# A change to a kernel

A Trainium2 kernel in Tile. Each change is traced through the code before it is run; then its result is given, and at the end why.

## The inputs

From the reference program:

~~~python
D_MODEL = 1024
BATCH = 1
SEQ = 1024
DEPTH = 1
DEC_BATCH = 8
DEC_SEQ = 1
PAST_LEN = 4096
PAGE_SIZE = 128
POOL_WINDOWS = (2, 4, 8, 16)
POOL_GROUPS = len(POOL_WINDOWS)
POOL_GROUP_WIDTH = 128
POOL_WIDTH = POOL_GROUPS * POOL_GROUP_WIDTH
POOL_BUF = max(POOL_WINDOWS) - 1
N_HEADS = 8
N_KV_HEADS = 2
HEAD_DIM = 64
GROUP = N_HEADS // N_KV_HEADS
Q_WIDTH = N_HEADS * HEAD_DIM
KV_WIDTH = N_KV_HEADS * HEAD_DIM
WINDOW = 128
BLOCK = WINDOW
D_FF = ((8 * D_MODEL + 3 * 256 - 1) // (3 * 256)) * 256
IN_WIDTH = POOL_WIDTH + Q_WIDTH + 2 * KV_WIDTH + 2 * D_MODEL
EPS = 1e-6
NEG = -1e30
kernel_name = "gated_pool_swa_hybrid_step"
_drawn_inputs = setup_inputs
def setup_inputs(seed: int = 0) -> dict:
    key = jax.random.key(seed)
    ks = jax.random.split(key, 20)
    w_buf = min(WINDOW, PAST_LEN)
    f32 = jnp.float32
    def nrm(k, shape, scale):
        return jax.random.normal(k, shape, f32) * scale
    return {
        "x_prompt": nrm(ks[0], (BATCH, SEQ, D_MODEL), 1.0),
        "x_sample": nrm(ks[1], (DEC_BATCH, DEC_SEQ, D_MODEL), 1.0),
        "cache_k": nrm(ks[2], (DEPTH, DEC_BATCH, w_buf, N_KV_HEADS, HEAD_DIM), 1.0),
        "cache_v": nrm(ks[3], (DEPTH, DEC_BATCH, w_buf, N_KV_HEADS, HEAD_DIM), 1.0),
        "state_pool": nrm(ks[4], (DEPTH, DEC_BATCH, POOL_BUF, POOL_WIDTH), 1.0),
        "norm1": 1.0 + nrm(ks[5], (DEPTH, D_MODEL), 0.05),
        "w_in": nrm(ks[6], (DEPTH, D_MODEL, IN_WIDTH), D_MODEL ** -0.5),
        "q_norm": 1.0 + nrm(ks[7], (DEPTH, HEAD_DIM), 0.05),
        "k_norm": 1.0 + nrm(ks[8], (DEPTH, HEAD_DIM), 0.05),
        "sinks": nrm(ks[9], (DEPTH, N_HEADS), 0.5),
        "pool_mix_w": nrm(ks[10], (DEPTH, POOL_GROUPS, POOL_GROUP_WIDTH, POOL_GROUP_WIDTH), POOL_GROUP_WIDTH ** -0.5),
        "pool_scale": 1.0 + nrm(ks[11], (DEPTH, POOL_WIDTH), 0.1),
        "w_pool_proj": nrm(ks[12], (DEPTH, POOL_WIDTH, D_MODEL), POOL_WIDTH ** -0.5),
        "w_attn_proj": nrm(ks[13], (DEPTH, Q_WIDTH, D_MODEL), Q_WIDTH ** -0.5),
        "w_out": nrm(ks[14], (DEPTH, D_MODEL, D_MODEL), D_MODEL ** -0.5),
        "norm2": 1.0 + nrm(ks[15], (DEPTH, D_MODEL), 0.05),
        "w_gate": nrm(ks[16], (DEPTH, D_MODEL, D_FF), D_MODEL ** -0.5),
        "w_up": nrm(ks[17], (DEPTH, D_MODEL, D_FF), D_MODEL ** -0.5),
        "w_down": nrm(ks[18], (DEPTH, D_FF, D_MODEL), D_FF ** -0.5),
    }
def setup_inputs(seed=0):
    import zlib
    import numpy as np
    out = dict(_drawn_inputs(seed))
    spreads = {}
    factors = {'q_norm': 8.0, 'sinks': 31.828}
    for name, (base, spread) in spreads.items():
        noise = np.random.default_rng([zlib.crc32(name.encode()), seed]).standard_normal(out[name].shape)
        drawn = base * np.exp(spread * noise) if base else spread * noise
        out[name] = __import__('jax').numpy.asarray(drawn.astype(out[name].dtype))
    for name, factor in factors.items():
        out[name] = (out[name] * factor).astype(out[name].dtype)
    return out
~~~

## The kernel

This version passes the check below. Parts that the changes do not touch are left out, as marked.

~~~python
from contextlib import ExitStack
import concourse.bass as bass
import concourse.tile as tile
from concourse import mybir
from concourse.masks import make_identity
F32 = mybir.dt.float32
F32R = mybir.dt.float32r
I32 = mybir.dt.int32
AF = mybir.ActivationFunctionType
ALU = mybir.AluOpType
AX = mybir.AxisListType
PSUM = bass.MemoryType.PSUM
DRAM = bass.MemoryType.DRAM
P = 128
NS = 8
SEQ = 1024
NT = NS + SEQ
KD = 8
D_FF = 2816
NF = D_FF // P
NEG = -1e30
EPS = 1e-6
CH = ((0, 264), (264, 384), (648, 384))
CB = ((0, 1), (2, 3, 4), (5, 6, 7))
_TC = dict(schedule_with_timeline_sim=True)
GROUPS = ((0, 6), (6, 12), (12, 18), (18, 22))
def hybrid_step(tc, x_prompt, x_sample, cache_k, cache_v, state_pool, norm1, w_in, q_norm, k_norm, sinks,
# ... lines 28 to 31 left out
    V, A, G, T, SP = nc.vector, nc.scalar, nc.gpsimd, nc.tensor, nc.sync
    def pool(name, bufs=1, side="left", **kw):
        es = ExitStack()
        p = es.enter_context(tc.tile_pool(name=name, bufs=bufs, side=side, reuse_waits="tile", **kw))
        return p, es
    def psum_pool(name, bufs):
        es = ExitStack()
        p = es.enter_context(tc.tile_pool(name=name, bufs=bufs, space=PSUM, reuse_waits="tile"))
        return p, es
    const, const_es = pool("const")
    wp, wp_es = pool("wp")
    tmp, tmp_es = pool("tmp", bufs=4)
    scr, scr_es = pool("scr", space=DRAM)
    def t512(name):
        return tmp.tile([P, 512], F32, tag="t512", name=name)
    warm = const.tile([P, 1], F32, name="warm")
    V.memset(warm, 1.0)
    A.activation(warm, warm, AF.Square)
    ident = const.tile([P, P], F32, name="ident")
    make_identity(nc, ident)
    ones = const.tile([P, P], F32, name="ones")
    G.memset(ones, 1.0)
    bones = const.tile([P, P], F32, name="bones")
# ... lines 55 to 57 left out
    mask = const.tile([P, 256], F32, name="mask")
    G.memset(mask, 0.0)
    G.affine_select(out=mask, in_=mask, pattern=[[1, 256]], base=0, channel_multiplier=-1,
                    compare_op=ALU.is_ge, fill=NEG)
    G.affine_select(out=mask, in_=mask, pattern=[[-1, 256]], base=128, channel_multiplier=1,
                    compare_op=ALU.is_ge, fill=NEG)
    mask0 = const.tile([P, 256], F32, name="mask0")
    G.tensor_copy(mask0, mask)
    G.memset(mask0[:, 0:128], NEG)
    icnt = const.tile([P, 16], F32, name="icnt")
    for i in range(16):
        G.memset(icnt[:, i:i + 1], 1.0 / (i + 1))
    bm64 = const.tile([64, 8], F32, name="bm64")
    G.memset(bm64, 1.0)
    G.affine_select(out=bm64, in_=bm64, pattern=[[-8, 8]], base=0, channel_multiplier=1,
                    compare_op=ALU.is_ge, fill=0.0)
    G.affine_select(out=bm64, in_=bm64, pattern=[[8, 8]], base=7, channel_multiplier=-1,
                    compare_op=ALU.is_ge, fill=0.0)
    sinkb = const.tile([P, 8], F32, name="sinkb")
    knb = const.tile([P, 64], F32, name="knb")
    sink64 = const.tile([64, 1], F32, name="sink64")
    def late_vectors():
        SP.dma_start(sinkb, sinks.broadcast_to([P, 8]))
        SP.dma_start(knb, k_norm.broadcast_to([P, 64]))
        for b in range(8):
            SP.dma_start(sink64[8 * b:8 * b + 8, :], sinks.rearrange("o h -> h o"))
    cols = const.tile([P, 22], F32, name="cols")
# ... lines 85 to 87 left out
    knc = cols[:, 21:22]
    qn8 = const.tile([P, 1], F32, name="qn8")
    rq = const.tile([P, 8, 2, 4], F32, name="rq")
    ssq = const.tile([P, 8, 2, 4], F32, name="ssq")
    qks = const.tile([P, 5, NS], F32, name="qks")
    vst = const.tile([NS, P], F32, name="vst")
    def rsqrt(y, v, n, parts, e):
        a = const.tile([P, 40], F32, tag="rs_a", bufs=2, name="rs_a")[:parts, :n]
        e.tensor_scalar(y.bitcast(I32), v.bitcast(I32), -0.5, 1597463007.0, op0=ALU.mult, op1=ALU.add)
        for _ in range(3):
# ... lines 98 to 105 left out
    def rstd_of(ss, n, inv, name, parts=P, e=G):
        v = const.tile([P, 40], F32, tag="rs_v", bufs=2, name="rs_v")[:parts, :n]
        y = const.tile([P, 40], F32, tag="rs_y", bufs=3, name=name)[:parts, :n]
        V.tensor_scalar(v, ss, inv, EPS, op0=ALU.mult, op1=ALU.add)
        rsqrt(y, v, n, parts, e)
        return y
    def wsplit(raw, nk, e=V, p=None, bufs=5):
        hi = (p or wp).tile([P, 4, P], F32R, tag="whi", bufs=bufs, name="whi")[:, :nk]
        lo = (p or wp).tile([P, 4, P], F32R, tag="wlo", bufs=bufs, name="wlo")[:, :nk]
        A.copy(hi, raw)
        e.tensor_sub(lo, raw, hi.bitcast(F32))
        return hi, lo
    def wraw(nk=4):
        return wp.tile([P, 4, P], F32, tag="wraw", bufs=3, name="wraw")[:, :nk]
    def wload(view, k0, k1, c0, e=V):
        us = []
        for k in range(k0, k1, 4):
            n = min(4, k1 - k)
            raw = wraw(n)
            SP.dma_start(raw, view[:, k:k + n, c0:c0 + P])
            us.append((n,) + wsplit(raw, n, e))
        return [(hi[:, i], lo[:, i]) for n, hi, lo in us for i in range(n)]
    def wload_q(j, e=V, p=None, bufs=5):
        us = []
        for k in range(0, 8, 4):
            raw = wraw()
            for half in range(2):
                c0 = 512 + 64 * (j + 4 * half)
                SP.dma_start(raw[:, :, 64 * half:64 * half + 64], win_v[:, k:k + 4, c0:c0 + 64])
            us.append(wsplit(raw, 4, e, p, bufs))
        return [(hi[:, i], lo[:, i]) for hi, lo in us for i in range(4)]
    def wload_attn(c0):
        raw = wraw()
        for half in range(2):
            SP.dma_start(raw[64 * half:64 * half + 64], wap_v[half][:, :, c0:c0 + P])
        hi, lo = wsplit(raw, 4)
        return [(hi[:, i], lo[:, i]) for i in range(4)]
    def mm(ps, ws, rhs):
        n = len(ws)
        for k, (wh, wl) in enumerate(ws):
# ... lines 146 to 148 left out
            T.matmul(ps, lhsT=wl, rhs=xh, start=False, stop=(k == n - 1))
    def split(hi, lo, src, e=V):
        A.copy(hi, src)
        e.tensor_sub(lo, src, hi.bitcast(F32))
    win_v = w_in[0].rearrange("(k p) c -> p k c", p=P)
# ... lines 154 to 159 left out
    xscr = scr.tile([P, KD, NT], F32, name="xscr")
# ... lines 161 to 164 left out
    pend = []
    def defer(fn, n=1):
        pend.append([n, fn])
    def tick():
        for e in list(pend):
            e[0] -= 1
            if e[0] <= 0:
                pend.remove(e)
                e[1]()
    def flush():
        while pend:
            tick()
    u1, u1_es = pool("u1", bufs=28)
    def unit(p, name, dt=F32):
        return p.tile([P, NT], dt, tag="u", name=name)
    ps1, ps1_es = psum_pool("ps1", 8)
    def bank(name):
        return ps1.tile([P, 512], F32, tag="ps", name=name)
    hTh = [unit(u1, f"hTh{k}", F32R) for k in range(KD)]
    hTl = [unit(u1, f"hTl{k}", F32R) for k in range(KD)]
    QTh, QTl = [], []
    bcp, bcp_es = pool("bcp", side="right")
    bc1 = unit(bcp, "bc1")
    t0p, t0p_es = pool("t0p", side="right")
    kvp, kvp_es = pool("kv", side="right")
    Kh = kvp.tile([P, P + SEQ], F32R, name="Kh")
    Kl = kvp.tile([P, P + SEQ], F32R, name="Kl")
    Vh = kvp.tile([P, 8, 192], F32R, name="Vh")
    Vl = kvp.tile([P, 8, 192], F32R, name="Vl")
    st, st_es = pool("st", side="right")
    def vectors(r0, r1):
        rows = t512("rows")
        srcs = [(norm1, 0, 8), (norm2, 8, 8), (pool_scale, 16, 4)]
        for src, r, n in srcs:
            if r0 <= r < r1:
                SP.dma_start(rows[r - r0:r - r0 + n, :P], src.rearrange("o (r c) -> (o r) c", c=P))
        for half in range(2):
            for src, r in ((q_norm, 20), (k_norm, 21)):
                if r0 <= r < r1:
                    SP.dma_start(rows[r - r0:r - r0 + 1, half * 64:half * 64 + 64], src)
        pc = bank("pc")
        T.transpose(pc[:, :r1 - r0], rows[:r1 - r0, :P], ident[:r1 - r0, :r1 - r0])
        V.tensor_copy(cols[:, r0:r1], pc[:, :r1 - r0])
    def vectors2():
        vectors(8, 22)
        V.tensor_scalar(qn8, cols[:, 20:21], 0.125, None, op0=ALU.mult)
        for t in (Kh, Kl):
            G.memset(t[:, 0:P].bitcast(F32), 0.0)
        for t in (Vh, Vl):
            G.memset(t[:, :, 64:128].bitcast(F32), 0.0)
    def norm_load(c):
        tiles = []
        if c == 0:
            xt = st.tile([NS, 1024], F32, name="xs")
            SP.dma_start(xt, x_sample[:, 0])
            tiles.append((NS, 0, xt))
        for i, b in enumerate(CB[c]):
            xt = unit(u1, "xr")
            for q in range(2):
                SP.dma_start(xt[:, 512 * q:512 * q + 512], x_prompt[0, b * P:(b + 1) * P, 512 * q:512 * q + 512])
            tiles.append((P, (NS if c == 0 else 0) + P * i, xt))
        return tiles
    def norm_stats(c, tiles):
        nt = len(tiles)
        ss = const.tile([P, 4], F32, tag="ss", bufs=2, name="ss")
        if c == 0:
            V.memset(ss, 1.0)
        for i, (n, off, xt) in enumerate(tiles):
            junk = unit(u1, "junk")
            if i % 2:
                A.activation(junk[:n, :1024], xt[:n, :1024], AF.Square, accum_out=ss[:n, i:i + 1])
            else:
                V.tensor_tensor_reduce(junk[:n, :1024], xt[:n, :1024], xt[:n, :1024], op0=ALU.mult, op1=ALU.add,
                                       scale=1.0, scalar=0.0, accum_out=ss[:n, i:i + 1])
        return rstd_of(ss[:, :nt], nt, 1.0 / 1024, "rstd1")
    def norm_turn(c, tiles):
        c0, N = CH[c]
        for k in range(KD):
            pt = bank("pt")
            for n, off, xt in tiles:
                T.transpose(pt[:, off:off + n], xt[:n, k * P:(k + 1) * P], ident[:n, :n])
            hi, lo = hTh[k][:, c0:c0 + N], hTl[k][:, c0:c0 + N]
            A.activation(hi, pt[:, :N], AF.Copy, scale=g1[k])
            V.scalar_tensor_tensor(lo, pt[:, :N], g1[k], hi.bitcast(F32), ALU.mult, ALU.subtract)
            xT = st.tile([P, 384], F32, tag="xT", bufs=8, name="xT")[:, :N]
            A.copy(xT, pt[:, :N])
            SP.dma_start(xscr[:, k, c0:c0 + N], xT)
    def norm_bc(c, tiles, rstd):
        c0, N = CH[c]
        pb = bank("pb")
        for i, (n, off, xt) in enumerate(tiles):
            dg = t512("dg")
            V.tensor_scalar(dg[:n, :n], ident[:n, :n], rstd[:n, i:i + 1], None, op0=ALU.mult)
            T.matmul(pb[:, off:off + n], lhsT=ones[:n, :], rhs=dg[:n, :n], start=True, stop=True)
        A.copy(bc1[:, c0:c0 + N], pb[:, :N])
    def bc_of(c):
        return bc1[:, CH[c][0]:CH[c][0] + CH[c][1]]
    def rhs_of(hi, lo, c):
        c0, N = CH[c]
        return lambda k: (hi[k][:, c0:c0 + N], lo[k][:, c0:c0 + N])
    def group(ws, hi, lo, c, ps):
        ps = ps[:, :CH[c][1]]
        mm(ps, ws, rhs_of(hi, lo, c))
        return ps
    def do_k(ws, c):
        N, nb, o = CH[c][1], len(CB[c]), (NS if c == 0 else 0)
        b0 = CB[c][0]
        ps = group(ws, hTh, hTl, c, bank("pk"))
        def rest():
# ... lines 274 to 277 left out
            def token_major():
# ... lines 279 to 283 left out
                ss = const.tile([P, 8], F32, tag="kss", bufs=2, name="kss")[:, :2 * nb]
# ... lines 285 to 295 left out
                def back():
                    pt2 = bank("pk2")[:, :nb * P]
                    for i in range(nb):
                        T.transpose(pt2[:, i * P:(i + 1) * P], kt[:, i * P:(i + 1) * P], ident)
                    sl = slice(P + b0 * P, P + (b0 + nb) * P)
                    A.activation(Kh[:, sl], pt2, AF.Copy, scale=knc)
                    V.scalar_tensor_tensor(Kl[:, sl], pt2, knc, Kh[:, sl].bitcast(F32), ALU.mult, ALU.subtract)
                defer(back, 3)
            tick()
            defer(token_major)
        return rest
    def do_v(ws, c):
        N, nb, o = CH[c][1], len(CB[c]), (NS if c == 0 else 0)
        b0 = CB[c][0]
        ps = group(ws, hTh, hTl, c, bank("pv"))
        def rest():
            vr = t512("vr")[:, :N]
            V.tensor_mul(vr, ps, bc_of(c))
            def token_major():
                pt = bank("pvt")
                for i in range(nb):
                    T.transpose(pt[:, i * P:(i + 1) * P], vr[:, o + i * P:o + (i + 1) * P], ident)
                if c == 0:
                    T.transpose(pt[:NS, 384:512], vr[:, :NS], ident)
                pv = pt[:, :nb * P].rearrange("p (b c) -> p b c", c=P)
                for kv in range(2):
                    A.copy(Vh[:, b0:b0 + nb, 128 * kv:128 * kv + 64], pv[:, :, 64 * kv:64 * kv + 64])
                for kv in range(2):
                    dst = slice(128 * kv, 128 * kv + 64)
                    V.tensor_sub(Vl[:, b0:b0 + nb, dst], pv[:, :, 64 * kv:64 * kv + 64],
                                 Vh[:, b0:b0 + nb, dst].bitcast(F32))
                if c == 0:
                    V.tensor_copy(vst, pt[:NS, 384:512])
                    SP.dma_start(new_v_sample[0, :, 127].rearrange("b h d -> b (h d)"), vst)
                if CB[c][-1] == 7:
                    nv = t512("nv")[:, :P]
                    V.tensor_copy(nv, pt[:, (nb - 1) * P:nb * P])
                    SP.dma_start(new_v_prompt[0, 0].rearrange("t h d -> t (h d)"), nv)
            tick()
            defer(token_major)
        return rest
    def do_q(ws, c, j, bank):
        c0, N = CH[c]
        nb, o, b0 = len(CB[c]), (NS if c == 0 else 0), CB[c][0]
        if c == 0:
            QTh.append(unit(u1, f"QTh{j}", F32R))
            QTl.append(unit(u1, f"QTl{j}", F32R))
        ps = group(ws, hTh, hTl, c, bank("pq"))
        def rest():
            qr = t512("qr")[:, :N]
            V.tensor_mul(qr, ps, bc_of(c))
            hi = QTh[j][:, c0:c0 + N]
            A.activation(hi, qr, AF.Copy, scale=qn8)
            sq = t512("qsq")[:, :N]
            A.activation(sq, qr, AF.Square)
            V.scalar_tensor_tensor(QTl[j][:, c0:c0 + N], qr, qn8, hi.bitcast(F32), ALU.mult, ALU.subtract)
            if c == 0:
                V.tensor_copy(qks[:, j], qr[:, :NS])
            def stats():
                pt = bank("pqt")[:, :nb * P]
                for i in range(nb):
                    T.transpose(pt[:, i * P:(i + 1) * P], sq[:, o + i * P:o + (i + 1) * P], ident)
                V.reduce_sum(ssq[:, b0:b0 + nb, :, j], pt.rearrange("p (b g d) -> p b g d", g=2, d=64), axis=AX.X)
                if j == 3:
                    r = rstd_of(ssq[:, b0:b0 + nb].rearrange("p b g j -> p (b g j)"), nb * 8, 1.0 / 64, "rstdq")
                    V.tensor_copy(rq[:, b0:b0 + nb].rearrange("p b g j -> p (b g j)"), r)
            tick()
            defer(stats)
        return rest
    vectors(0, 8)
    tl = [norm_load(0)]
    wk = wload(win_v, 0, 8, 1024, G)
    tl.append(norm_load(1))
    wv = wload(win_v, 0, 8, 1152, G)
    norm_turn(0, tl[0])
    rs = [norm_stats(0, tl[0])]
    rk = do_k(wk, 0)
    norm_turn(1, tl[1])
    vectors2()
    wq = wload_q(0, G, st, 2)
    tl.append(norm_load(2))
    norm_bc(0, tl[0], rs[0])
    rk()
    rs.append(norm_stats(1, tl[1]))
    do_v(wv, 0)()
    do_q(wq, 0, 0, bank)()
    late_vectors()
    rk = do_k(wk, 1)
    norm_turn(2, tl[2])
    norm_bc(1, tl[1], rs[1])
    rk()
    rs.append(norm_stats(2, tl[2]))
    do_v(wv, 1)()
    do_q(wq, 1, 0, bank)()
    rk = do_k(wk, 2)
    norm_bc(2, tl[2], rs[2])
    rk()
    do_v(wv, 2)()
    do_q(wq, 2, 0, bank)()
    for j in range(1, 3):
        wq = wload_q(j)
        for c in range(3):
            do_q(wq, c, j, bank)()
    flush()
    st_es.close()
    ps1_es.close()
    at, at_es = pool("at", bufs=2, side="right")
    ps2, ps2_es = psum_pool("ps2", 1)
    u = [unit(u1, f"uu{g}") for g in range(4)]
    def ptile(tag, name):
        return ps2.tile([P, 512], F32, tag=tag, bufs=2, name=name)
    tm = [unit(t0p, "t0")]
    class Att:
        pass
    def att_scores(b, kv):
        q0 = NS + P * b
        d0 = 64 * kv
        mk = mask if b else mask0
        a = Att()
        a.pr = pr = at.tile([P, 4, 256], F32, tag="p", bufs=3, name="pr")
        mx = at.tile([P, 4], F32, tag="mx", bufs=3, name="mx")
        nm = at.tile([P, 4], F32, tag="nm", bufs=3, name="nm")
        dn = at.tile([P, 4], F32, tag="dn", bufs=3, name="dn")
        es = at.tile([P, 4], F32, tag="es", bufs=3, name="es")
        kh = Kh[d0:d0 + 64, P * b:P * b + 256]
        kl = Kl[d0:d0 + 64, P * b:P * b + 256]
        for jp in range(2):
            s = ptile("s", "s")
            for jj in range(2):
                j = 2 * jp + jj
                sv = s[:, 256 * jj:256 * jj + 256]
                qh = QTh[j][d0:d0 + 64, q0:q0 + P]
                ql = QTl[j][d0:d0 + 64, q0:q0 + P]
                T.matmul(sv, lhsT=qh, rhs=kh, start=True, stop=False)
                T.matmul(sv, lhsT=qh, rhs=kl, start=False, stop=False)
                T.matmul(sv, lhsT=ql, rhs=kh, start=False, stop=True)
                V.tensor_tensor_reduce(pr[:, j], sv, mk, op0=ALU.add, op1=ALU.max,
                                       scale=rq[:, b, kv, j:j + 1], scalar=sinkb[:, 4 * kv + j:4 * kv + j + 1],
                                       accum_out=mx[:, j:j + 1])
        V.tensor_scalar(nm, mx, -1.0, None, op0=ALU.mult)
        V.tensor_sub(es, sinkb[:, 4 * kv:4 * kv + 4], mx)
        for j in range(4):
            A.activation(pr[:, j], pr[:, j], AF.Exp, bias=nm[:, j:j + 1], accum_out=dn[:, j:j + 1])
        A.activation(es, es, AF.Exp)
        V.tensor_add(dn, dn, es)
        V.reciprocal(dn, dn)
        for j in range(4):
            a.ins = G.tensor_scalar(pr[:, j], pr[:, j], dn[:, j:j + 1], None, op0=ALU.mult)
        return a
    def att_transpose(b, kv, a):
        a.ph, a.pl = {}, {}
        for hf in ((0, 1) if b else (1,)):
            pt = ptile("t", "pt")
            for j in range(4):
                T.transpose(pt[:, P * j:P * j + P], a.pr[:, j, P * hf:P * hf + P], ident)
            a.ph[hf] = at.tile([P, 512], F32R, tag="ph", bufs=3, name="ph")
            a.pl[hf] = at.tile([P, 512], F32R, tag="pl", bufs=3, name="pl")
            split(a.ph[hf], a.pl[hf], pt)
    py = [None]
    def att_values(b, kv, a):
        q0 = NS + P * b
        d0 = 64 * kv
        halves = (0, 1) if b else (1,)
        if kv == 0:
            py[0] = ptile("y", "py")
        i, n = 0, 3 * len(halves)
        for hf in halves:
            vh = Vh[:, b - 1 + hf, d0:d0 + P]
            vl = Vl[:, b - 1 + hf, d0:d0 + P]
            for lh, rh in ((vh, a.ph), (vh, a.pl), (vl, a.ph)):
                T.matmul(py[0], lhsT=lh, rhs=rh[hf], start=(kv == 0 and i == 0), stop=(kv == 1 and i == n - 1))
                i += 1
        if kv == 1:
            for j in range(4):
                A.copy(QTh[j][:, q0:q0 + P], py[0][:, P * j:P * j + P])
            for j in range(4):
                V.tensor_sub(QTl[j][:, q0:q0 + P], py[0][:, P * j:P * j + P], QTh[j][:, q0:q0 + P].bitcast(F32))
    sums = const.tile([P, 4, 8], F32, name="sums")
    def pool_state():
        sm = t512("sps")
        SP.dma_start(sm[:120], state_pool[0].rearrange("b t c -> (b t) c"))
        pt = ptile("t", "pts")
        for g in range(4):
            T.transpose(pt[:, 120 * g:120 * g + 120], sm[:120, P * g:P * g + P], ident[:120, :120])
        stT = pt[:, 0:480].rearrange("p (g b t) -> p g b t", g=4, b=8)
        for g in range(4):
            V.reduce_sum(sums[:, g], stT[:, g, :, 16 - (2 << g):15], axis=AX.X)
    def u_group(g, c):
        c0, N = CH[c]
        if c == 0:
            wu_[0] = wload(win_v, 0, 8, P * g)
        ps = group(wu_[0], hTh, hTl, c, ptile("mm", "pu"))
        V.tensor_mul(u[g][:, c0:c0 + N], ps, bc_of(c))
        tick()
    wu_ = [None]
    def pool_means(g):
        w = 2 << g
        ug = u[g]
        po = bank3("po")
        T.transpose(po[:15, 0:P], ug[:, NT - 15:NT], ident)
        T.transpose(po[:NS, P:2 * P], ug[:, 0:NS], ident)
        ob = t512("ob")
        V.tensor_copy(ob[:15, 0:P], po[:15, 0:P])
        V.tensor_copy(ob[:NS, P:2 * P], po[:NS, P:2 * P])
        SP.dma_start(new_pool_prompt[0, 0, :, P * g:P * g + P], ob[:15, 0:P])
        SP.dma_start(new_pool_sample[0, :, 14, P * g:P * g + P], ob[:NS, P:2 * P])
        V.tensor_add(sums[:, g], sums[:, g], ug[:, 0:NS])
        src = ug[:, NS:NT]
        sw = [unit(u2, "sw")[:, :SEQ] for _ in range(min(2, g + 1))]
        for i in range(g + 1):
            d = 1 << i
            dst = sw[i % 2]
            V.tensor_add(dst[:, d:], src[:, d:], src[:, :SEQ - d])
            V.tensor_copy(dst[:, :d], src[:, :d])
            src = dst
        out = ug[:, NS:NT]
        hd = const.tile([P, 16], F32, tag="hd", bufs=2, name="hd")[:, :w]
        V.tensor_mul(hd, src[:, :w], icnt[:, :w])
        V.tensor_sub(hd, hd, out[:, :w])
        V.scalar_tensor_tensor(out, src, 1.0 / w, out, ALU.mult, ALU.subtract)
        V.tensor_copy(out[:, :w], hd)
        V.scalar_tensor_tensor(ug[:, 0:NS], sums[:, g], 1.0 / w, ug[:, 0:NS], ALU.mult, ALU.subtract)
        Eh.append(unit(u2, "Eh", F32R))
        El.append(unit(u2, "El", F32R))
        for c0, N in CH:
            split(Eh[g][:, c0:c0 + N], El[g][:, c0:c0 + N], ug[:, c0:c0 + N])
    def sample_attention():
        sm = at.tile([P, 40], F32, tag="sm", bufs=1, name="sqs")
# ... lines 524 to 565 left out
        mx = at.tile([64, 4], F32, tag="smx", bufs=1, name="smx")
# ... lines 567 to 574 left out
        z = at.tile([64, 8], F32, tag="sz", bufs=1, name="sz")
# ... lines 576 to 595 left out
        yv = pY[:, 0:64].rearrange("p (b h) -> p h b", h=8)
        for kv in range(2):
            d = slice(64 * kv, 64 * kv + 64)
            for j in range(4):
                A.copy(QTh[j][d, 0:NS], yv[d, 4 * kv + j])
        for kv in range(2):
            d = slice(64 * kv, 64 * kv + 64)
            for j in range(4):
                V.tensor_sub(QTl[j][d, 0:NS], yv[d, 4 * kv + j], QTh[j][d, 0:NS].bitcast(F32))
    wq = wload_q(3)
    bq = lambda name: ptile("mm" if name == "pq" else "t", name)
    do_q(wq, 0, 3, bq)()
    fill = [lambda c=c: do_q(wq, c, 3, bq)() for c in (1, 2)]
    fill += [lambda g=g, c=c: u_group(g, c) for g in range(4) for c in range(3)]
    wg0 = []
    def gate0(c):
        if c == 0:
            wg0.append(wload(win_v, 0, 8, 1280))
        ps = group(wg0[0], hTh, hTl, c, ptile("mm", "pg0"))
        V.tensor_mul(tm[0][:, CH[c][0]:CH[c][0] + CH[c][1]], ps, bc_of(c))
        tick()
    fill += [lambda c=c: gate0(c) for c in range(3)]
    flush()
    pool_state()
    sample = sample_attention()
    units = [(b, kv) for b in range(8) for kv in range(2)]
    live = {}
    for i in range(len(units) + 2):
        if i < 16:
            live[i] = att_scores(*units[i])
        if fill:
            fill.pop(0)()
        else:
            tick()
        if 0 <= i - 1 < 16:
            att_transpose(*units[i - 1], live[i - 1])
        if 0 <= i - 2 < 16:
            att_values(*units[i - 2], live[i - 2])
        if i >= 2:
            next(sample, None)
    for _ in sample:
        pass
    flush()
# ... lines 639 to 641 left out
    u2, u2_es = pool("u2", bufs=11, side="right")
    ps3, ps3_es = psum_pool("ps3", 8)
    def bank3(name):
        return ps3.tile([P, 512], F32, tag="ps", name=name)
    with tc.issue_after(live[15].ins.ins):
        shift_caches()
    Eh, El = [], []
    raw = wraw()
    SP.dma_start(raw, pool_mix_w[0].rearrange("g c d -> c g d"))
    mh, ml = wsplit(raw, 4)
    def mix(g):
        for c in range(3):
            c0, N = CH[c]
            ps = bank3("pm")[:, :N]
            mm(ps, [(mh[:, g], ml[:, g])], lambda k: (Eh[g][:, c0:c0 + N], El[g][:, c0:c0 + N]))
            A.activation(Eh[g][:, c0:c0 + N], ps, AF.Copy, scale=psc[g])
            V.scalar_tensor_tensor(El[g][:, c0:c0 + N], ps, psc[g], Eh[g][:, c0:c0 + N].bitcast(F32),
                                   ALU.mult, ALU.subtract)
    def gate(col0, m, out):
        ws = wload(win_v, 0, 8, col0 + P * m)
        for c in range(3):
            c0, N = CH[c]
            ps = group(ws, hTh, hTl, c, bank3("pg"))
            V.tensor_mul(out[:, c0:c0 + N], ps, bc_of(c))
            A.activation(out[:, c0:c0 + N], out[:, c0:c0 + N], AF.Sigmoid)
            tick()
    A.activation(tm[0], tm[0], AF.Sigmoid)
    for m in range(1, 8):
        tm.append(unit(u2 if m < 4 else u1, f"t{m}"))
        if m < 5:
            pool_means(m - 1)
            defer(lambda g=m - 1: mix(g), 4)
        gate(1280, m, tm[m])
    flush()
    for m in range(8):
        ws = wload(wpp_v, 0, 4, P * m)
        for c in range(3):
            c0, N = CH[c]
            ps = group(ws, Eh, El, c, bank3("pa"))
            V.tensor_mul(tm[m][:, c0:c0 + N], ps, tm[m][:, c0:c0 + N])
    sg = []
    for m in range(8):
        sg.append(unit(u2, f"sg{m}"))
        gate(2304, m, sg[m])
    Mh, Ml = [], []
    for m in range(8):
        ws = wload_attn(P * m)
        Mh.append(unit(u1, "mh", F32R))
        Ml.append(unit(u1, "ml", F32R))
        for c in range(3):
            c0, N = CH[c]
            ps = group(ws, QTh, QTl, c, bank3("pb2"))
            s = sg[m][:, c0:c0 + N]
            V.tensor_mul(s, ps, s)
            V.tensor_add(s, tm[m][:, c0:c0 + N], s)
            split(Mh[m][:, c0:c0 + N], Ml[m][:, c0:c0 + N], s)
    x2 = []
    for m in range(8):
        x2m = unit(u1 if m > 3 else u2 if m else t0p, f"x2_{m}")
        SP.dma_start(x2m, xscr[:, m])
        x2.append(x2m)
    h2h = [unit(u1 if k < 4 else u2, f"h2h{k}", F32R) for k in range(8)]
    h2l = [unit(u1 if k < 4 else u2, f"h2l{k}", F32R) for k in range(8)]
    bc2 = unit(bcp, "bc2")
    acc = [None] * 3
    def out_proj(ws, m, c):
        c0, N = CH[c]
        ps = group(ws, Mh, Ml, c, bank3("pw"))
        xv = x2[m][:, c0:c0 + N]
        V.tensor_add(xv, ps, xv)
        hi, lo = h2h[m][:, c0:c0 + N], h2l[m][:, c0:c0 + N]
        A.activation(hi, xv, AF.Copy, scale=g2[m])
# ... lines 714 to 726 left out
    def norm2_stats(c):
        c0, N = CH[c]
        nb, o = len(CB[c]), (NS if c == 0 else 0)
# ... lines 730 to 732 left out
        ss = const.tile([P, 4], F32, tag="ss", bufs=2, name="ss2")
# ... lines 734 to 751 left out
    for m in range(8):
        ws = wload(wo_v, 0, 8, P * m)
        for c in range(3):
            out_proj(ws, m, c)
            if m == 7:
                defer(lambda c=c: norm2_stats(c))
    def m_gate(ws, c):
        c0, N = CH[c]
        ps = group(ws, h2h, h2l, c, bank3("pg2"))
# ... lines 761 to 764 left out
        return s
    def m_up(ws, c, s, sh, sl):
        c0, N = CH[c]
        ps = group(ws, h2h, h2l, c, bank3("pu2"))
# ... lines 769 to 772 left out
    for f0, f1 in GROUPS:
        sh, sl = [], []
# ... lines 775 to 781 left out
        last = f1 == NF
        for m in range(8):
            ws = wload(wd_v, f0, f1, P * m)
            for c in range(3):
# ... lines 786 to 804 left out
                if last:
                    defer(store)
    flush()
    for e in (u2_es, t0p_es, bcp_es, ps3_es, u1_es, scr_es, tmp_es, wp_es, const_es):
        e.close()
_INS = ["x_prompt", "x_sample", "cache_k", "cache_v", "state_pool", "norm1", "w_in", "q_norm", "k_norm", "sinks",
        "pool_mix_w", "pool_scale", "w_pool_proj", "w_attn_proj", "w_out", "norm2", "w_gate", "w_up", "w_down"]
_OUTS = [(1, 1024, 1024), (8, 1, 1024), (1, 1, 128, 2, 64), (1, 1, 128, 2, 64), (1, 1, 15, 512),
         (1, 8, 128, 2, 64), (1, 8, 128, 2, 64), (1, 8, 15, 512)]
def kernel(**inputs):
# ... lines 815 to 819 left out
    for name in _INS:
        a = _np.ascontiguousarray(inputs[name])
        arrays[f"in_{name}_dram"] = a
        args.append(nc.dram_tensor(f"in_{name}_dram", a.shape, mybir.dt.from_np(a.dtype), kind="ExternalInput").ap())
    for i, shape in enumerate(_OUTS):
        args.append(nc.dram_tensor(f"out_{i}_dram", shape, F32, kind="ExternalOutput").ap())
# ... lines 826 to 830 left out
~~~

## The check

Each version is built for the chip and then run in the instruction-level simulator with its race detector on. The run must end, and the outputs must be finite and agree with the reference within bounds. A version can fail by a data race, a semaphore race, a deadlock, NaN or inf, wrong values, a read of memory that it has not written, or a refusal by the build. The simulator fills memory that was never written with NaN and refuses most reads of bytes that still belong to an earlier tile. Tile gives a tile its slot at its first write; tiles of one tag take their slots in the order in which the code first writes them, while other ready work may be reordered; a deadlock over slots is found when the kernel is built. The race detector takes semaphore waits and drains, with what follows from them, as order. Queue order serves between TensorE's matmuls and transposes, except in the row-tile case below; on another engine it does not order a compute instruction's write after an earlier compute instruction's read, whatever the distance. It also counts as data races, when nothing orders them, two engines on one PSUM bank and 32-partition quadrant, reads included; two matmuls from different row tiles of one tiling mode into one bank and quadrant; and two Pool instructions in which different Q7 cores both read or both write the same 16 partitions, the cores being counted from each operand's start partition. A wait on an engine's compute instruction covers its earlier compute instructions. Most reads of SBUF or PSUM bytes last written under another tensor's name are refused, padding included.

## Change 1, to the kernel above

~~~diff
--- before.py
+++ after.py
@@ -23,6 +23,9 @@
 CH = ((0, 264), (264, 384), (648, 384))
 CB = ((0, 1), (2, 3, 4), (5, 6, 7))
 _TC = dict(schedule_with_timeline_sim=True)
+FILLS = (2, 2, 2, 1, 1, 1, 1, 1, 1, 1, 1, 1, 1, 1, 1, 2, 3, 4)
+NG = 3
+HALF = ((slice(0, 64), slice(64, 128)), (slice(64, 128), slice(0, 64)))
 GROUPS = ((0, 6), (6, 12), (12, 18), (18, 22))
 def hybrid_step(tc, x_prompt, x_sample, cache_k, cache_v, state_pool, norm1, w_in, q_norm, k_norm, sinks,
                 pool_mix_w, pool_scale, w_pool_proj, w_attn_proj, w_out, norm2, w_gate, w_up, w_down,
@@ -55,15 +58,12 @@
     G.memset(bones, 0.0)
     G.memset(bones[0:64, 0:64], 1.0)
     G.memset(bones[64:128, 64:128], 1.0)
-    mask = const.tile([P, 256], F32, name="mask")
+    mask = const.tile([P, 384], F32, name="mask")
     G.memset(mask, 0.0)
-    G.affine_select(out=mask, in_=mask, pattern=[[1, 256]], base=0, channel_multiplier=-1,
+    G.affine_select(out=mask, in_=mask, pattern=[[1, 384]], base=0, channel_multiplier=-1,
                     compare_op=ALU.is_ge, fill=NEG)
-    G.affine_select(out=mask, in_=mask, pattern=[[-1, 256]], base=128, channel_multiplier=1,
+    G.affine_select(out=mask, in_=mask, pattern=[[-1, 384]], base=128, channel_multiplier=1,
                     compare_op=ALU.is_ge, fill=NEG)
-    mask0 = const.tile([P, 256], F32, name="mask0")
-    G.tensor_copy(mask0, mask)
-    G.memset(mask0[:, 0:128], NEG)
     icnt = const.tile([P, 16], F32, name="icnt")
     for i in range(16):
         G.memset(icnt[:, i:i + 1], 1.0 / (i + 1))
@@ -109,7 +109,7 @@
         V.tensor_scalar(v, ss, inv, EPS, op0=ALU.mult, op1=ALU.add)
         rsqrt(y, v, n, parts, e)
         return y
-    def wsplit(raw, nk, e=V, p=None, bufs=5):
+    def wsplit(raw, nk, e=V, p=None, bufs=4):
         hi = (p or wp).tile([P, 4, P], F32R, tag="whi", bufs=bufs, name="whi")[:, :nk]
         lo = (p or wp).tile([P, 4, P], F32R, tag="wlo", bufs=bufs, name="wlo")[:, :nk]
         A.copy(hi, raw)
@@ -125,7 +125,7 @@
             SP.dma_start(raw, view[:, k:k + n, c0:c0 + P])
             us.append((n,) + wsplit(raw, n, e))
         return [(hi[:, i], lo[:, i]) for n, hi, lo in us for i in range(n)]
-    def wload_q(j, e=V, p=None, bufs=5):
+    def wload_q(j, e=V, p=None, bufs=4):
         us = []
         for k in range(0, 8, 4):
             raw = wraw()
@@ -182,15 +182,15 @@
         return ps1.tile([P, 512], F32, tag="ps", name=name)
     hTh = [unit(u1, f"hTh{k}", F32R) for k in range(KD)]
     hTl = [unit(u1, f"hTl{k}", F32R) for k in range(KD)]
-    QTh, QTl = [], []
+    QA, QB = [], []
     bcp, bcp_es = pool("bcp", side="right")
     bc1 = unit(bcp, "bc1")
-    t0p, t0p_es = pool("t0p", side="right")
+    t0p, t0p_es = pool("t0p", bufs=2, side="right")
+    kp, kp_es = pool("kp", bufs=3, side="right")
     kvp, kvp_es = pool("kv", side="right")
-    Kh = kvp.tile([P, P + SEQ], F32R, name="Kh")
-    Kl = kvp.tile([P, P + SEQ], F32R, name="Kl")
-    Vh = kvp.tile([P, 8, 192], F32R, name="Vh")
-    Vl = kvp.tile([P, 8, 192], F32R, name="Vl")
+    Kh = [unit(kp, f"Kh{kv}", F32R) for kv in range(2)]
+    Kl = unit(kp, "Kl", F32R)
+    VV = kvp.tile([P, 8, 4, 64], F32R, name="VV")
     st, st_es = pool("st", side="right")
     def vectors(r0, r1):
         rows = t512("rows")
@@ -208,10 +208,6 @@
     def vectors2():
         vectors(8, 22)
         V.tensor_scalar(qn8, cols[:, 20:21], 0.125, None, op0=ALU.mult)
-        for t in (Kh, Kl):
-            G.memset(t[:, 0:P].bitcast(F32), 0.0)
-        for t in (Vh, Vl):
-            G.memset(t[:, :, 64:128].bitcast(F32), 0.0)
     def norm_load(c):
         tiles = []
         if c == 0:
@@ -297,9 +293,12 @@
                     pt2 = bank("pk2")[:, :nb * P]
                     for i in range(nb):
                         T.transpose(pt2[:, i * P:(i + 1) * P], kt[:, i * P:(i + 1) * P], ident)
-                    sl = slice(P + b0 * P, P + (b0 + nb) * P)
-                    A.activation(Kh[:, sl], pt2, AF.Copy, scale=knc)
-                    V.scalar_tensor_tensor(Kl[:, sl], pt2, knc, Kh[:, sl].bitcast(F32), ALU.mult, ALU.subtract)
+                    sl = slice(b0 * P, (b0 + nb) * P)
+                    for kv, (d, e) in enumerate(HALF):
+                        A.activation(Kh[kv][d, sl], pt2[d], AF.Copy, scale=knc[d])
+                        V.scalar_tensor_tensor(Kl[d, sl], pt2[d], knc[d], Kh[kv][d, sl].bitcast(F32),
+                                               ALU.mult, ALU.subtract)
+                        G.tensor_copy(Kh[kv][e, sl], Kh[kv][d, sl])
                 defer(back, 3)
             tick()
             defer(token_major)
@@ -317,13 +316,8 @@
                     T.transpose(pt[:, i * P:(i + 1) * P], vr[:, o + i * P:o + (i + 1) * P], ident)
                 if c == 0:
                     T.transpose(pt[:NS, 384:512], vr[:, :NS], ident)
-                pv = pt[:, :nb * P].rearrange("p (b c) -> p b c", c=P)
-                for kv in range(2):
-                    A.copy(Vh[:, b0:b0 + nb, 128 * kv:128 * kv + 64], pv[:, :, 64 * kv:64 * kv + 64])
-                for kv in range(2):
-                    dst = slice(128 * kv, 128 * kv + 64)
-                    V.tensor_sub(Vl[:, b0:b0 + nb, dst], pv[:, :, 64 * kv:64 * kv + 64],
-                                 Vh[:, b0:b0 + nb, dst].bitcast(F32))
+                vb = VV[:, b0:b0 + nb]
+                split(vb[:, :, 0:4:3], vb[:, :, 1:3], pt[:, :nb * P].rearrange("p (b g d) -> p b g d", g=2, d=64))
                 if c == 0:
                     V.tensor_copy(vst, pt[:NS, 384:512])
                     SP.dma_start(new_v_sample[0, :, 127].rearrange("b h d -> b (h d)"), vst)
@@ -334,21 +328,23 @@
             tick()
             defer(token_major)
         return rest
-    def do_q(ws, c, j, bank):
+    def do_q(ws, c, j, bank, last=False):
         c0, N = CH[c]
         nb, o, b0 = len(CB[c]), (NS if c == 0 else 0), CB[c][0]
         if c == 0:
-            QTh.append(unit(u1, f"QTh{j}", F32R))
-            QTl.append(unit(u1, f"QTl{j}", F32R))
+            QA.append(unit(u1, f"QA{j}", F32R))
+            QB.append(unit(u1, f"QB{j}", F32R))
         ps = group(ws, hTh, hTl, c, bank("pq"))
         def rest():
             qr = t512("qr")[:, :N]
             V.tensor_mul(qr, ps, bc_of(c))
-            hi = QTh[j][:, c0:c0 + N]
-            A.activation(hi, qr, AF.Copy, scale=qn8)
+            qa, qb = QA[j][:, c0:c0 + N], QB[j][:, c0:c0 + N]
+            for q, (d, e) in zip((qa, qb), HALF):
+                A.activation(q[d], qr[d], AF.Copy, scale=qn8[d])
             sq = t512("qsq")[:, :N]
             A.activation(sq, qr, AF.Square)
-            V.scalar_tensor_tensor(QTl[j][:, c0:c0 + N], qr, qn8, hi.bitcast(F32), ALU.mult, ALU.subtract)
+            for q, (d, e) in zip((qa, qb), HALF):
+                V.scalar_tensor_tensor(q[e], qr[d], qn8[d], q[d].bitcast(F32), ALU.mult, ALU.subtract)
             if c == 0:
                 V.tensor_copy(qks[:, j], qr[:, :NS])
             def stats():
@@ -356,7 +352,7 @@
                 for i in range(nb):
                     T.transpose(pt[:, i * P:(i + 1) * P], sq[:, o + i * P:o + (i + 1) * P], ident)
                 V.reduce_sum(ssq[:, b0:b0 + nb, :, j], pt.rearrange("p (b g d) -> p b g d", g=2, d=64), axis=AX.X)
-                if j == 3:
+                if last:
                     r = rstd_of(ssq[:, b0:b0 + nb].rearrange("p b g j -> p (b g j)"), nb * 8, 1.0 / 64, "rstdq")
                     V.tensor_copy(rq[:, b0:b0 + nb].rearrange("p b g j -> p (b g j)"), r)
             tick()
@@ -365,37 +361,40 @@
     vectors(0, 8)
     tl = [norm_load(0)]
     wk = wload(win_v, 0, 8, 1024, G)
+    wv = wload(win_v, 0, 8, 1152, G)
+    wq = wload_q(0, G, st, 2)
     tl.append(norm_load(1))
-    wv = wload(win_v, 0, 8, 1152, G)
     norm_turn(0, tl[0])
+    after = [do_k(wk, 0)]
     rs = [norm_stats(0, tl[0])]
-    rk = do_k(wk, 0)
+    after.append(do_v(wv, 0))
     norm_turn(1, tl[1])
+    after.append(do_q(wq, 0, 0, bank))
     vectors2()
-    wq = wload_q(0, G, st, 2)
     tl.append(norm_load(2))
     norm_bc(0, tl[0], rs[0])
-    rk()
     rs.append(norm_stats(1, tl[1]))
-    do_v(wv, 0)()
-    do_q(wq, 0, 0, bank)()
-    late_vectors()
     rk = do_k(wk, 1)
+    for f in after:
+        f()
     norm_turn(2, tl[2])
+    rv = do_v(wv, 1)
     norm_bc(1, tl[1], rs[1])
     rk()
+    rv()
+    late_vectors()
+    do_q(wq, 1, 0, bank)()
     rs.append(norm_stats(2, tl[2]))
-    do_v(wv, 1)()
-    do_q(wq, 1, 0, bank)()
     rk = do_k(wk, 2)
+    rv = do_v(wv, 2)
     norm_bc(2, tl[2], rs[2])
     rk()
-    do_v(wv, 2)()
+    rv()
     do_q(wq, 2, 0, bank)()
-    for j in range(1, 3):
-        wq = wload_q(j)
-        for c in range(3):
-            do_q(wq, c, j, bank)()
+    wqs = {}
+    for j in (1, 2):
+        wqs[j] = wload_q(j)
+        do_q(wqs[j], 0, j, bank)()
     flush()
     st_es.close()
     ps1_es.close()
@@ -404,32 +403,33 @@
     u = [unit(u1, f"uu{g}") for g in range(4)]
     def ptile(tag, name):
         return ps2.tile([P, 512], F32, tag=tag, bufs=2, name=name)
-    tm = [unit(t0p, "t0")]
+    tm = [unit(t0p, f"t{m}") for m in range(2)]
     class Att:
         pass
     def att_scores(b, kv):
         q0 = NS + P * b
-        d0 = 64 * kv
-        mk = mask if b else mask0
+        d = HALF[kv][0]
+        k0 = P * max(b - 1, 0)
+        mk = mask[:, 0:256] if b else mask[:, 128:384]
         a = Att()
         a.pr = pr = at.tile([P, 4, 256], F32, tag="p", bufs=3, name="pr")
         mx = at.tile([P, 4], F32, tag="mx", bufs=3, name="mx")
         nm = at.tile([P, 4], F32, tag="nm", bufs=3, name="nm")
         dn = at.tile([P, 4], F32, tag="dn", bufs=3, name="dn")
         es = at.tile([P, 4], F32, tag="es", bufs=3, name="es")
-        kh = Kh[d0:d0 + 64, P * b:P * b + 256]
-        kl = Kl[d0:d0 + 64, P * b:P * b + 256]
+        q_all = (QA, QB)[kv]
+        kh = Kh[kv][:, k0:k0 + 256]
+        kl = Kl[d, k0:k0 + 256]
         for jp in range(2):
             s = ptile("s", "s")
             for jj in range(2):
                 j = 2 * jp + jj
                 sv = s[:, 256 * jj:256 * jj + 256]
-                qh = QTh[j][d0:d0 + 64, q0:q0 + P]
-                ql = QTl[j][d0:d0 + 64, q0:q0 + P]
-                T.matmul(sv, lhsT=qh, rhs=kh, start=True, stop=False)
-                T.matmul(sv, lhsT=qh, rhs=kl, start=False, stop=False)
-                T.matmul(sv, lhsT=ql, rhs=kh, start=False, stop=True)
-                V.tensor_tensor_reduce(pr[:, j], sv, mk, op0=ALU.add, op1=ALU.max,
+                T.matmul(sv, lhsT=q_all[j][:, q0:q0 + P], rhs=kh, start=True, stop=False)
+                T.matmul(sv, lhsT=q_all[j][d, q0:q0 + P], rhs=kl, start=False, stop=True)
+            for jj in range(2):
+                j = 2 * jp + jj
+                V.tensor_tensor_reduce(pr[:, j], s[:, 256 * jj:256 * jj + 256], mk, op0=ALU.add, op1=ALU.max,
                                        scale=rq[:, b, kv, j:j + 1], scalar=sinkb[:, 4 * kv + j:4 * kv + j + 1],
                                        accum_out=mx[:, j:j + 1])
         V.tensor_scalar(nm, mx, -1.0, None, op0=ALU.mult)
@@ -440,36 +440,42 @@
         V.tensor_add(dn, dn, es)
         V.reciprocal(dn, dn)
         for j in range(4):
-            a.ins = G.tensor_scalar(pr[:, j], pr[:, j], dn[:, j:j + 1], None, op0=ALU.mult)
+            if j == 0:
+                a.ins = G.tensor_scalar(pr[:, j], pr[:, j], dn[:, j:j + 1], None, op0=ALU.mult)
+            elif j == 3:
+                A.activation(pr[:, j], pr[:, j], AF.Copy, scale=dn[:, j:j + 1])
+            else:
+                V.tensor_scalar(pr[:, j], pr[:, j], dn[:, j:j + 1], None, op0=ALU.mult)
         return a
     def att_transpose(b, kv, a):
         a.ph, a.pl = {}, {}
-        for hf in ((0, 1) if b else (1,)):
+        for hf in range(min(b + 1, 2)):
             pt = ptile("t", "pt")
             for j in range(4):
                 T.transpose(pt[:, P * j:P * j + P], a.pr[:, j, P * hf:P * hf + P], ident)
             a.ph[hf] = at.tile([P, 512], F32R, tag="ph", bufs=3, name="ph")
             a.pl[hf] = at.tile([P, 512], F32R, tag="pl", bufs=3, name="pl")
             split(a.ph[hf], a.pl[hf], pt)
-    py = [None]
+    yt = [None]
     def att_values(b, kv, a):
         q0 = NS + P * b
-        d0 = 64 * kv
-        halves = (0, 1) if b else (1,)
+        d, e = HALF[kv]
         if kv == 0:
-            py[0] = ptile("y", "py")
-        i, n = 0, 3 * len(halves)
-        for hf in halves:
-            vh = Vh[:, b - 1 + hf, d0:d0 + P]
-            vl = Vl[:, b - 1 + hf, d0:d0 + P]
-            for lh, rh in ((vh, a.ph), (vh, a.pl), (vl, a.ph)):
-                T.matmul(py[0], lhsT=lh, rhs=rh[hf], start=(kv == 0 and i == 0), stop=(kv == 1 and i == n - 1))
-                i += 1
+            yt[0] = t512("yt")
+        y = yt[0]
+        py = ptile("y", "py")
+        n = min(b + 1, 2)
+        for hf in range(n):
+            vv = VV[:, max(b - 1, 0) + hf, 2 * kv:2 * kv + 2].rearrange("p g d -> p (g d)")
+            T.matmul(py, lhsT=vv, rhs=a.ph[hf], start=(hf == 0), stop=False)
+            T.matmul(py, lhsT=vv, rhs=a.pl[hf], start=False, stop=(hf == n - 1))
+        A.copy(y[d], py[e])
+        V.tensor_add(y[d], py[d], y[d])
         if kv == 1:
             for j in range(4):
-                A.copy(QTh[j][:, q0:q0 + P], py[0][:, P * j:P * j + P])
+                a.ya = A.copy(QA[j][:, q0:q0 + P], y[:, P * j:P * j + P])
             for j in range(4):
-                V.tensor_sub(QTl[j][:, q0:q0 + P], py[0][:, P * j:P * j + P], QTh[j][:, q0:q0 + P].bitcast(F32))
+                a.yv = V.tensor_sub(QB[j][:, q0:q0 + P], y[:, P * j:P * j + P], QA[j][:, q0:q0 + P].bitcast(F32))
     sums = const.tile([P, 4, 8], F32, name="sums")
     def pool_state():
         sm = t512("sps")
@@ -501,7 +507,7 @@
         SP.dma_start(new_pool_sample[0, :, 14, P * g:P * g + P], ob[:NS, P:2 * P])
         V.tensor_add(sums[:, g], sums[:, g], ug[:, 0:NS])
         src = ug[:, NS:NT]
-        sw = [unit(u2, "sw")[:, :SEQ] for _ in range(min(2, g + 1))]
+        sw = [unit(u2 if g < 3 else u1, "sw")[:, :SEQ] for _ in range(min(2, g + 1))]
         for i in range(g + 1):
             d = 1 << i
             dst = sw[i % 2]
@@ -515,8 +521,8 @@
         V.scalar_tensor_tensor(out, src, 1.0 / w, out, ALU.mult, ALU.subtract)
         V.tensor_copy(out[:, :w], hd)
         V.scalar_tensor_tensor(ug[:, 0:NS], sums[:, g], 1.0 / w, ug[:, 0:NS], ALU.mult, ALU.subtract)
-        Eh.append(unit(u2, "Eh", F32R))
-        El.append(unit(u2, "El", F32R))
+        Eh.append(unit(u2 if g < 3 else u1, "Eh", F32R))
+        El.append(unit(u2 if g < 3 else u1, "El", F32R))
         for c0, N in CH:
             split(Eh[g][:, c0:c0 + N], El[g][:, c0:c0 + N], ug[:, c0:c0 + N])
     def sample_attention():
@@ -597,52 +603,60 @@
         for kv in range(2):
             d = slice(64 * kv, 64 * kv + 64)
             for j in range(4):
-                A.copy(QTh[j][d, 0:NS], yv[d, 4 * kv + j])
+                A.copy(QA[j][d, 0:NS], yv[d, 4 * kv + j])
         for kv in range(2):
             d = slice(64 * kv, 64 * kv + 64)
             for j in range(4):
-                V.tensor_sub(QTl[j][d, 0:NS], yv[d, 4 * kv + j], QTh[j][d, 0:NS].bitcast(F32))
-    wq = wload_q(3)
-    bq = lambda name: ptile("mm" if name == "pq" else "t", name)
-    do_q(wq, 0, 3, bq)()
-    fill = [lambda c=c: do_q(wq, c, 3, bq)() for c in (1, 2)]
-    fill += [lambda g=g, c=c: u_group(g, c) for g in range(4) for c in range(3)]
-    wg0 = []
-    def gate0(c):
-        if c == 0:
-            wg0.append(wload(win_v, 0, 8, 1280))
-        ps = group(wg0[0], hTh, hTl, c, ptile("mm", "pg0"))
-        V.tensor_mul(tm[0][:, CH[c][0]:CH[c][0] + CH[c][1]], ps, bc_of(c))
-        tick()
-    fill += [lambda c=c: gate0(c) for c in range(3)]
-    flush()
-    pool_state()
-    sample = sample_attention()
-    units = [(b, kv) for b in range(8) for kv in range(2)]
-    live = {}
-    for i in range(len(units) + 2):
-        if i < 16:
-            live[i] = att_scores(*units[i])
-        if fill:
-            fill.pop(0)()
-        else:
+                V.tensor_sub(QB[j][d, 0:NS], yv[d, 4 * kv + j], QA[j][d, 0:NS].bitcast(F32))
+    if True:
+        wqs[3] = wload_q(3)
+        bq = lambda name: ptile("mm" if name == "pq" else "t", name)
+        do_q(wqs[3], 0, 3, bq, True)()
+        def q_fill(j, c, load, last=False):
+            if load:
+                wqs[j] = wload_q(j)
+            do_q(wqs[j], c, j, bq, last)()
+        fill = [lambda a=a: q_fill(*a) for a in ((3, 1, False), (2, 1, False), (1, 1, True, True),
+                                                 (1, 2, False), (2, 2, True), (3, 2, True, True))]
+        fill += [lambda g=g, c=c: u_group(g, c) for g in range(4) for c in range(3)]
+        wg = [None]
+        def gate_fill(m, c):
+            if c == 0:
+                wg[0] = wload(win_v, 0, 8, 1280 + P * m)
+                if m > 1:
+                    tm.append(unit(kp, f"t{m}"))
+            ps = group(wg[0], hTh, hTl, c, ptile("mm", "pg0"))
+            V.tensor_mul(tm[m][:, CH[c][0]:CH[c][0] + CH[c][1]], ps, bc_of(c))
             tick()
-        if 0 <= i - 1 < 16:
-            att_transpose(*units[i - 1], live[i - 1])
-        if 0 <= i - 2 < 16:
-            att_values(*units[i - 2], live[i - 2])
-        if i >= 2:
-            next(sample, None)
-    for _ in sample:
-        pass
-    flush()
+        fill += [lambda m=m, c=c: gate_fill(m, c) for m in range(NG) for c in range(3)]
+        flush()
+        pool_state()
+        sample = sample_attention()
+        units = [(b, kv) for b in range(8) for kv in range(2)]
+        live = {}
+        for i, nf in enumerate(FILLS):
+            if i < 16:
+                live[i] = att_scores(*units[i])
+            for _ in range(nf):
+                fill.pop(0)()
+            if not nf:
+                tick()
+            if 0 <= i - 1 < 16:
+                att_transpose(*units[i - 1], live[i - 1])
+            if 0 <= i - 2 < 16:
+                att_values(*units[i - 2], live[i - 2])
+            if i >= 3:
+                next(sample, None)
+        for _ in sample:
+            pass
+        flush()
     ps2_es.close()
     at_es.close()
     kvp_es.close()
-    u2, u2_es = pool("u2", bufs=11, side="right")
+    u2, u2_es = pool("u2", bufs=7, side="right")
     ps3, ps3_es = psum_pool("ps3", 8)
     def bank3(name):
-        return ps3.tile([P, 512], F32, tag="ps", name=name)
+        return ps3.tile([P, 512], F32, tag="p2" if name == "po" else "ps", bufs=2 if name == "po" else 6, name=name)
     with tc.issue_after(live[15].ins.ins):
         shift_caches()
     Eh, El = [], []
@@ -665,12 +679,16 @@
             V.tensor_mul(out[:, c0:c0 + N], ps, bc_of(c))
             A.activation(out[:, c0:c0 + N], out[:, c0:c0 + N], AF.Sigmoid)
             tick()
-    A.activation(tm[0], tm[0], AF.Sigmoid)
-    for m in range(1, 8):
-        tm.append(unit(u2 if m < 4 else u1, f"t{m}"))
-        if m < 5:
-            pool_means(m - 1)
-            defer(lambda g=m - 1: mix(g), 4)
+    with tc.issue_after(live[15].ya.ins):
+        for m in range(NG):
+            A.activation(tm[m], tm[m], AF.Sigmoid)
+    for m in range(NG, 8):
+        tm.append(unit(kp if m < 5 else u2 if m < 6 else u1, f"t{m}"))
+        g = m - NG
+        if g < 4:
+            with tc.issue_after(live[15].yv.ins):
+                pool_means(g)
+            defer(lambda g=g: mix(g), 4)
         gate(1280, m, tm[m])
     flush()
     for m in range(8):
@@ -681,7 +699,7 @@
             V.tensor_mul(tm[m][:, c0:c0 + N], ps, tm[m][:, c0:c0 + N])
     sg = []
     for m in range(8):
-        sg.append(unit(u2, f"sg{m}"))
+        sg.append(unit(u2 if m < 6 else u1, f"sg{m}"))
         gate(2304, m, sg[m])
     Mh, Ml = [], []
     for m in range(8):
@@ -690,17 +708,17 @@
         Ml.append(unit(u1, "ml", F32R))
         for c in range(3):
             c0, N = CH[c]
-            ps = group(ws, QTh, QTl, c, bank3("pb2"))
+            ps = group(ws, QA, QB, c, bank3("pb2"))
             s = sg[m][:, c0:c0 + N]
             V.tensor_mul(s, ps, s)
             V.tensor_add(s, tm[m][:, c0:c0 + N], s)
             split(Mh[m][:, c0:c0 + N], Ml[m][:, c0:c0 + N], s)
     x2 = []
     for m in range(8):
-        x2m = unit(u1 if m > 3 else u2 if m else t0p, f"x2_{m}")
+        x2m = unit(u1 if m > 4 else kp if m > 1 else t0p, f"x2_{m}")
         SP.dma_start(x2m, xscr[:, m])
         x2.append(x2m)
-    h2h = [unit(u1 if k < 4 else u2, f"h2h{k}", F32R) for k in range(8)]
+    h2h = [unit(u1 if k < 5 else u2, f"h2h{k}", F32R) for k in range(8)]
     h2l = [unit(u1 if k < 4 else u2, f"h2l{k}", F32R) for k in range(8)]
     bc2 = unit(bcp, "bc2")
     acc = [None] * 3
@@ -805,7 +823,7 @@
                 if last:
                     defer(store)
     flush()
-    for e in (u2_es, t0p_es, bcp_es, ps3_es, u1_es, scr_es, tmp_es, wp_es, const_es):
+    for e in (u2_es, kp_es, t0p_es, bcp_es, ps3_es, u1_es, scr_es, tmp_es, wp_es, const_es):
         e.close()
 _INS = ["x_prompt", "x_sample", "cache_k", "cache_v", "state_pool", "norm1", "w_in", "q_norm", "k_norm", "sinks",
         "pool_mix_w", "pool_scale", "w_pool_proj", "w_attn_proj", "w_out", "norm2", "w_gate", "w_up", "w_down"]
~~~

### Trace

1. Hunks in order.
- Constants `FILLS` (18 trips, sum 27), `NG = 3`, `HALF`.
- `mask` becomes [P,384]; `mask0` is removed.
- `wsplit`, `wload_q`: tags `whi`/`wlo` go from 5 to 4 slots.
- `QA/QB` replace `QTh/QTl`; `t0p` gets 2 slots; new pool `kp` (3 slots) holds `Kh[0]`, `Kh[1]`, `Kl`; `VV` [P,8,4,64].
- The memsets of the K and V padding are removed.
- `back`: half-partition writes, GpSimd copy across halves.
- `do_v`: strided split into `VV`.
- `do_q`: hi on half d, lo on half e; `last` replaces `j == 3`.
- Prologue reordered; `wqs[1]`, `wqs[2]` used for chunk 0 only.
- `att_scores`, `att_transpose`, `att_values`, `yt` in tag `t512`.
- `pool_means`, `sample_attention`: pools and names.
- Fill loop; `u2` 7 slots; `ps3` split 2+6; later pool choices.

2. Is the fill count right? 6 `q_fill` + 12 `u_group` + 9 `gate_fill` = 27; `FILLS` gives 6 + 12 + 2 + 3 + 4 = 27. Every pop finds an entry.

3. Do four weight slots suffice? Slots go by write order, 2 units per load.
- `wk` holds 2, `wv` holds 2; `wq` of j=0 sits in `st` with 2. `wqs[1]` waits for `wk` to end at `do_k(wk, 2)`, `wqs[2]` for `do_v(wv, 2)`; both lie earlier in the code.
- `wqs[3]` is written while `wqs[2]` is still owed to `(2, 1, False)`. `wqs[1]` had its last reader in `do_q(wqs[1], 0, 1, bank)`, since its next fill reloads. Live: 2 + 2 = 4.
- `(1, 1, True, True)` loads after `(3,1,False)`, the last reader of `wqs[3]`; the second `wqs[1]` lives to `(1,2,False)`; `(2,2,True)` and `(3,2,True,True)` reload. The peak is 4.
- `wload(wd_v, f0, f1, ...)` with 6 k-blocks makes 2 units. No slot cycle appears here.

4. PSUM `ps1` (8 slots, one tag) in the new prologue. Write order: pc, 8 pt, pk0, pv0, 8 pt, pq0, pc, pb0, pk1. pk0, pv0, pq0, pk1 are held until `bc1` is written: 4 slots. The pt tiles free through `A.activation`, `V.scalar_tensor_tensor` and `A.copy`, so pb0 finds one of the other 4. `after` then frees three. pt of chunk 2, pv1, pb1 pass with pk1 and pv1 held. No cycle.

5. Is `rq` written before each read? `att_scores(b, kv)` reads `rq[:, b, kv, j]`.
- Chunk 0 (blocks 0,1): `do_q(wqs[3], 0, 3, bq, True)` then `flush()`; ssq j=0,1,2 were flushed earlier.
- Trip 0: fills (3,1), (2,1). Trip 1: (1,1,last) defers its stats, and the `tick()` in (1,2) runs them, writing `rq` blocks 2–4. First reader is trip 4 (b=2).
- Trip 2: (2,2), (3,2,last); its stats run at the tick of `u_group(0,0)` in trip 3. Blocks 5–7 are first read in trip 10.
- Each earlier j's stats ran at the next fill's tick, so `ssq` is full when `rstd_of` reads it.

6. Mask and key ranges. `mask[p, x]` is 0 for p ≤ x ≤ p+128. For b=0, `mask[:, 128:384]` gives x = 128+y, kept for y ≤ p, which is causal over block 0, and block 1 (y ≥ 128) is masked. `k0 = 0` reads `Kh[kv][:, 0:256]`, written by `back` of chunk 0. For b=7, `k0 = 768`, columns 768..1023, inside `sl` of chunk 2 (640..1024). Columns 1024..1031 stay unread. With b=0, hf=0 takes `pr[:, j, 0:128]` and `VV[:, 0]`. The removed memsets guarded only padding that no longer exists.

7. Arithmetic of the stacked products. `QA` = [hi; lo] of the kv0 head, `Kh[0]` = [kh; kh], so the 128-row matmul gives qh·kh + ql·kh, and the second adds `QA[d]`·`Kl[d]`. For kv=1, `QB` has hi on 64:128, lo on 0:64, and d = 64:128 matches. `0:4:3` picks slots 0,3 (hi), `1:3` slots 1,2 (lo): kv0 reads (hi, lo), kv1 reads (lo, hi), so `py[d]` is the hi part and `py[e]` the lo part in both. The two groups in one bank `s` close one after the other, so the second `start=True` clears bits of a finished group only.

8. Two row tiles into one bank? The 128-row matmul and the 64-row one are different tiling modes; the check counts only different row tiles of one mode. Within one `s` tile both 64-row matmuls use the same d. The other kv uses a later `s` tile, written after the slot's VectorE readers.

9. Legality of the half-crossing operands. In `V.scalar_tensor_tensor(q[e], qr[d], qn8[d], q[d]...)` both SBUF inputs and the pointer start on the same partition; the Trainium skill, "VectorE: DVE Perf Modes", says the back end compares only the inputs' start partitions, so the shifted output is not refused on that ground. `A.copy(y[d], py[e])` has one input. `V.tensor_add(y[d], py[d], y[d])` has one PSUM input.

10. The GpSimd copy `G.tensor_copy(Kh[kv][e, sl], Kh[kv][d, sl])`. The check counts cores from each operand's start partition.
- kv=0: reads `Kh[0][0:64]` with cores 0–3, writes `Kh[0][64:128]` with cores 0–3. kv=1: reads `Kh[1][64:128]`, writes `Kh[1][0:64]`, cores 0–3.
- Question: do two Pool instructions both read, or both write, the same 16 partitions with different cores? Between the two copies, reads fall on 0:64 and 64:128, writes on 64:128 and 0:64: disjoint in each kind. Across chunks, the same kv uses the same cores.
- Against other Pool work: `wsplit` with `e=G`, `rsqrt` with `e=G` and the `pr[:, 0]` scaling start at partition 0 over 128 partitions, so partitions 64–79 belong to core 4 there and core 0 in the copy. Both write partitions 64–79. By data the copy waits on ScalarE's `Kh` write; `rstd_of` of the next chunk's stats or of `ssq` runs on GpSimd too, with no data link to it. If the rule goes by partitions alone and nothing orders the two, this is a race. The Trainium skill, "GPSIMD Engine Reference", ties the hazard to data another core wrote, and those instructions touch other tensors. On that reading no shared bytes exist unordered. The suspicion stays open but is weaker.

11. Slots of `u1` (28). At `ps1` close: 16 hT + QA/QB 0..2 = 22; QA3/QB3 make 24; `u` adds 4 = 28. `tm[2]` goes to `kp`, written in trip 16, after the last K reader in trip 15. Later: g=0..2 use `u2`: sw1+E2, then sw2+E2, sw2+E2, with `tm5` at m=5: Eh0, El0, Eh1, El1 hold 4; `tm5` is written after `pool_means(2)`, whose 2 sw + Eh2 = 7, and sw is free before El2; final 6 E + tm5 = 7. For g=3 in `u1`: u0..u2 freed give 3 slots; sw, sw, then Eh3 after sw free, El3, u3 frees; tm6, tm7 fill to 28. sg0..5 take the six freed E slots, sg6,7 the Eh3/El3 slots. hT frees 16 for Mh/Ml. x2 5..7, h2h 0..4, h2l 0..3 = 12 against freed QA/QB 8, tm6,7, sg6,7 = 12; `u2` needs 3+4 = 7. The counts fit exactly. The MLP allocation and `sample_attention` lines are left out.

12. Space: added 2×4128 (mask 512 net less 1024, t0p +4128, kp 12384 + VV 8192 against 21504); whi/wlo give back 4096; `u2` drops 4 units against kp 3 and t0p 1. Net is about level.

13. Weighing. No printed line gives a certain fault. The riskiest new access is the partition-shifted GpSimd copy; a Pool-core race there ranks first among possible failures, a build refusal or slot deadlock second. The forecast is a pass.

Verdict before the run: it passes the check (chance of passing: 57 in 100).

### Result

The version passed the check.

## Why change 1 passed

A near version deadlocked:

~~~text
DeadlockException: Deadlock detected!
Tile h2l7_5570 (needed by I-6343, InstTensorScalarPtr from kernel.py::732) is waiting for a slot of tag 'u' of pool 'u2' (bufs=7); all of that tag's slots are held by h2h4_5559, h2h5_5560, h2h6_5561, h2h7_5562, h2l4_5567, h2l5_5568, h2l6_5569.
Tile whi_6712 (needed by I-6714, InstTensorCopy from kernel.py::115) is waiting for a slot of tag 'whi' (without tag= or offset=, a tile's tag is its name) of pool 'wp' (bufs=4); all of that tag's slots are held by whi_6460, whi_6466, whi_6472, whi_6478.
[cut]
~~~

From that version to this one:

~~~diff
--- before.py
+++ after.py
@@ -716,8 +716,8 @@
     x2 = []
     for m in range(8):
-        x2m = unit(u1 if m > 3 else kp if m > 1 else t0p, f"x2_{m}")
+        x2m = unit(u1 if m > 4 else kp if m > 1 else t0p, f"x2_{m}")
         SP.dma_start(x2m, xscr[:, m])
         x2.append(x2m)
-    h2h = [unit(u1 if k < 4 else u2, f"h2h{k}", F32R) for k in range(8)]
+    h2h = [unit(u1 if k < 5 else u2, f"h2h{k}", F32R) for k in range(8)]
     h2l = [unit(u1 if k < 4 else u2, f"h2l{k}", F32R) for k in range(8)]
     bc2 = unit(bcp, "bc2")
~~~

Tag `u` of pool `u2` was cut from 11 slots to 7 by `pool("u2", bufs=7, side="right")`, and that count is where the near version broke. Every `h2h` and `h2l` tile is read by each `group(ws, h2h, h2l, c, ...)` of the MLP, so none is released before all sixteen are written. The rule comes from the check and the message: a tile gets a slot at its first write, and a tag whose holders cannot finish deadlocks at build, giving no program.

The near version had `h2h = [unit(u1 if k < 4 else u2, ...` beside the same split for `h2l`: 4 + 4 = 8 tiles for 7 slots. The message names seven holders, h2h4..7 and h2l4..6, with `h2l7_5570` waiting. The `whi` wait likely follows from it. The original kernel had the same `k < 4` split, protected by its 11 slots.

The line `u1 if k < 5 else u2` leaves 3 + 4 = 7. `u1 if m > 4 else kp if m > 1 else t0p` moves x2_4 into the third `kp` slot, so `u1` takes 3 + 5 + 4 = 12 tiles beside the 16 Mh/Ml, exactly 28.

The trace in hindsight. Step 11 decided it: "`u2` needs 3+4 = 7", and 12 + 16 = 28 in `u1`.

False steps:
- Step 12, the total: a unit is 1032 × 4 = 4128 bytes, but the old K/V tiles total 2×4608 + 2×6144 = 21504 against 20576, so "added 2×4128" overstates; only `t0p` adds one unit.
- Step 11, "written in trip 16": the nine `gate_fill` entries fall 2, 3 and 4 on trips 15, 16 and 17, so `tm[2]` is first written in trip 17. That is still after the last K reader in trip 15.

Step 10 left the Pool-core race open; the run settles it for the simulator's detector, not for the chip. Steps 3 and 11 rested partly on left-out MLP and `sample_attention` lines.

To carry over. When a change lowers a pool's `bufs` and redistributes long-lived tiles among pools, count per pool the tiles that one later matmul group reads together, such as all `h2h` and `h2l`, against that pool's slots.
